# A change to a kernel

A Trainium2 kernel in raw Bass. Each change is traced through the code before it is run; then its result is given, and at the end why.

## The inputs

From the reference program:

~~~python
D_MODEL = 1024
BATCH = 1
SEQ = 512
DEPTH = 1
PLE_DIM = 256
MIX_WIDTH = D_MODEL
ATTN_WIDTH = MIX_WIDTH // 2
CONV_WIDTH = MIX_WIDTH - ATTN_WIDTH
V_DIM = 64
NOPE_DIM = 64
ROPE_DIM = 32
N_ATTN_HEADS = ATTN_WIDTH // V_DIM
Q_RANK = D_MODEL // 4
KV_RANK = D_MODEL // 4
N_CONV_GROUPS = 8
CONV_K = 3
IN_COLS = Q_RANK + KV_RANK + ROPE_DIM + 3 * CONV_WIDTH
D_FF = ((8 * D_MODEL // 3 + 255) // 256) * 256
ROPE_THETA = 10000.0
Q_BLOCK = 128
EPS = 1e-6
DEPTH_2 = 2
CHUNK = 64
N_MIXERS = 2
RET_HEADS = 4
RET_DK = D_MODEL // RET_HEADS
RET_DV = 2 * RET_DK
RET_QK = RET_HEADS * RET_DK
RET_VW = RET_HEADS * RET_DV
ROPE_BASE = 10000.0
ATT_HEADS = 16
ATT_DH = D_MODEL // ATT_HEADS
PAST_CHUNKS = 8
BAND_PAST = PAST_CHUNKS * CHUNK
BAND = (PAST_CHUNKS + 1) * CHUNK
MAX_REL = 256
REL_TABLE = MAX_REL + CHUNK
D_FF_2 = 4 * D_MODEL
_drawn_inputs = setup_inputs
def setup_inputs(seed=0):
    out = dict(first_inputs(seed))
    for name, value in second_inputs(seed + 1).items():
        if name != "x":
            out[name + "_2"] = value
    return out
def setup_inputs(seed=0):
    import zlib
    import numpy as np
    out = dict(_drawn_inputs(seed))
    spreads = {}
    factors = {'ple_norm': 3.065,
     'mix_norm_g_2': 4.024,
     'ret_gn_g_2': 8.0,
     'att_rel_bias_2': 8.0,
     'mlp_norm_g_2': 3.259}
    for name, (base, spread) in spreads.items():
        noise = np.random.default_rng([zlib.crc32(name.encode()), seed]).standard_normal(out[name].shape)
        drawn = base * np.exp(spread * noise) if base else spread * noise
        out[name] = __import__('jax').numpy.asarray(drawn.astype(out[name].dtype))
    for name, factor in factors.items():
        out[name] = (out[name] * factor).astype(out[name].dtype)
    return out
~~~

## The kernel

This version passes the check below. Parts that the changes do not touch are left out, as marked.

~~~python
from contextlib import ExitStack
import concourse.bass as bass
from concourse import mybir
F32 = mybir.dt.float32
F32R = mybir.dt.float32r
I32 = mybir.dt.int32
ALU = mybir.AluOpType
ACT = mybir.ActivationFunctionType
P = 128
S = 512
D = 1024
KD = D // P
CH = 2048
# ... lines 14 to 33 left out
H2 = 16
DH = 64
REL_TABLE = 320
EXT = 640
# ... lines 38 to 51 left out
        self.upto = [sum(groups[:j]) for j in range(len(groups) + 1)]
        self.pair = ((self.groups + 1) // 2, self.groups // 2)
# ... lines 54 to 61 left out
    def chunk(self, j, i=0):
        return Chunk(self, j, i)
    def group(self, pos, i=0):
        return Group(self, pos, i)
class Chunk:
    def __init__(self, ph, j, i):
        self.slot = (ph.chunk0 + j) % 2
# ... lines 69 to 78 left out
class Group:
    def __init__(self, ph, pos, i):
        self.pair = pos % 2
        self.done = ph.group0 + pos + 1 + i * ph.groups
        self.empty = (ph.pair0[self.pair] + pos // 2) * 2 + i * (2 * ph.pair[self.pair])
        self.virgin = isinstance(self.empty, int) and self.empty == 0
    def bank(self, m):
        return 2 * self.pair + m
# ... lines 87 to 89 left out
UKV = Phase(MIX, [4])
UQ = Phase(UKV, [4])
WOUT = Phase(UQ, [1] * 4)
PROJ = Phase(WOUT, [4])
FFN = Phase(PROJ, [1] * 12, 2)
FFN_LAST = Phase(FFN, [1] * 10)
# ... lines 96 to 106 stand in the diff
N_CHUNKS = MLP_B.chunk0 + MLP_B.chunks * MLP_B.iters
class Norm:
    def __init__(self, prev, n, split):
        self.n, self.split = n, split
        self.index = prev.index + 1 if prev else 0
# ... lines 112 to 128 left out
SEMAPHORES = """x_in0 x_in1 p_in rows0_in rows_in pos_in ident_in freq_in kr_in mask_in ext_in ext_out bias_in0
 bias_in1 bias_in2 bias_in3 decay_in ret_tab_in krep_done out_done raw_ready0 raw_ready1 w_hi_ready w_lo_ready group_done
# ... lines 131 to 135 left out
 post_x o_zero ffn_hi ffn_lo ple_x ple_xhi ple_xlo ple_n ple_e
 ret_part ret_tmp ret_qk_hi ret_qk_lo ret_v_hi ret_s ret_sd ret_s_hi ret_s_lo ret_pv ret_o ret_sum
 ret_mean ret_d ret_sq ret_acc ret_var ret_ln ret_rstd ret_ys ret_gate ret_y ret_y_hi ret_y_lo
# ... lines 139 to 145 stand in the diff
        s = {name: ctx.enter_context(nc.semaphore(name)) for name in SEMAPHORES}
        raw_ready = [s["raw_ready0"], s["raw_ready1"]]
        pair_free = [s["pair_free0"], s["pair_free1"]]
# ... lines 149 to 151 left out
        probs_t = nc.alloc_sbuf_tensor_at("probs_t", (P, 8, S), F32R, offset=o_at)
        hn_hi = sb("hn_hi", [P, KD, S], F32R)
        hn_lo = sb("hn_lo", [P, KD, S], F32R)
        hid_at = nc.sbuf_base
        hid_hi = sb("hid_hi", [P, 16, S], F32R)
        hid_lo = sb("hid_lo", [P, 16, S], F32R)
# ... lines 158 to 160 left out
        w_hi = sb("w_hi", [P, 2, CH], F32R)
        w_lo = sb("w_lo", [P, 2, CH], F32R)
        scr = sb("scr", [P, 6, S])
        tab = sb("tab", [P, 2, S])
        aux = sb("aux", [P, 4, S])
# ... lines 166 to 169 left out
        ext = sb("ext", [H2, EXT])
# ... lines 171 to 175 left out
        ps = ctx.enter_context(nc.psum_tensor("ps", [P, 8, S], F32))
# ... lines 177 to 186 left out
        def ukv_parts():
            slot = UKV.chunk0 % 2
# ... lines 189 to 193 left out
        def uq_parts():
            slot = UQ.chunk0 % 2
# ... lines 196 to 218 left out
        class Attention:
            def __init__(self, heads):
                self.heads = heads
            def first(self, h):
                return h == 0
            def rows(self, h):
# ... lines 225 to 245 left out
        EARLY, LATE = (3, 2, 0), (1,)
# ... lines 247 to 254 left out
        class Pair:
            def __init__(self, p):
                self.p, self.group, self.half = p, p // 2, p % 2
                self.slot = 8 * (self.group % 2)
            def rows(self, b):
                return slice(64 * b, 64 * b + 64)
            def qk(self, b):
                q, k, r = self.slot + self.half, self.slot + 2 + self.half, self.rows(b)
                return [(hid_hi[r, q, :], hid_hi[r, k, :]), (hid_hi[r, q, :], hid_lo[r, k, :]),
                        (hid_lo[r, q, :], hid_hi[r, k, :])]
            def v_both(self, b, j):
# ... lines 266 to 274 stand in the diff
                at = b * 1280 + S_OFF[t]
                return sflat[:, at:at + 128 * (t + 1)]
            def score_ps(self, b, t):
                bank, at = {3: ((4, 7), 0), 1: ((4, 7), 0), 2: ((5, 6), 0), 0: ((5, 6), 384)}[t]
                return ps[:, bank[b], at:at + 128 * (t + 1)]
            def trans_ps(self, b, j):
                bank, at = {0: ((4, 7), 0), 1: ((5, 4), 0), 3: ((5, 4), 384), 2: ((6, 6), 256 * b)}[j]
# ... lines 282 to 287 stand in the diff
        def ret_score(j):
            b, at = {0: (4, 0), 1: (5, 0), 3: (5, 384), 2: (6, 0)}[j]
            return ps[:, b, at:at + 512 - 128 * j]
# ... lines 291 to 294 left out
        def _(sp):
            def load(c, src, k):
                if not c.early:
                    sp.wait_ge(s["w_lo_ready"], c.number - 1)
                cols = src.shape[-1]
                dst = raw[:, c.slot, 0:k * cols].rearrange("p (k c) -> p k c", k=k)
                sp.dma_start(dst, src).then_inc(raw_ready[c.slot], 16)
            w_in = T["w_in"][0].rearrange("(k p) c -> p k c", p=P)
            xt = o_buf[:, :, :].rearrange("p (t h) s -> p t (h s)", t=4)
            sp.dma_start(ident[:, :], T["c_ident"]).then_inc(s["ident_in"], 16)
            name, n = GAIN_ROWS[0]
            sp.dma_start(aux[0:n, 1, 0:P], gain_rows(name)).then_inc(s["rows0_in"], 16)
            load(MIX.chunk(0), w_in[:, :, 0:256], KD)
            for half in range(2):
                at = slice(half * 512, half * 512 + 512)
                for t in range(4):
                    sp.dma_start(xt[:, t, at], T["x"][0, t * P:(t + 1) * P, at]).then_inc(s[f"x_in{half}"], 16)
            load(MIX.chunk(1), w_in[:, :, 256:512], KD)
            for name, n in GAIN_ROWS[1:]:
                at = GAIN_AT[name]
                sp.dma_start(aux[at:at + n, 1, 0:P], gain_rows(name)).then_inc(s["rows_in"], 16)
            for half in range(2):
                for n, part in enumerate((1, 2, 0)):
                    at = CONV0 + part * CONV + half * 256
                    load(MIX.chunk(2 + 3 * half + n), w_in[:, :, at:at + 256], KD)
                    if half == 0 and n == 1:
                        sp.wait_ge(s["gains_t"], 2)
                        sp.dma_start(aux[:, 1, :], T["c_causal"]).then_inc(s["mask_in"], 16)
# ... lines 323 to 327 left out
            sp.wait_ge(s["conv_out"], 4)
# ... lines 329 to 333 left out
            sp.dma_start(tab[:, :, :], T["c_ret_rope"]).then_inc(s["ret_tab_in"], 16)
# ... lines 335 to 368 left out
            def load_mlp(ph, layer):
                w1 = T["mlp_w1_2"][layer].rearrange("(k p) (g m c) -> g m p k c", p=P, m=4, c=256)
                w2 = T["mlp_w2_2"][layer].rearrange("(g k p) (m c) -> g m p k c", p=P, k=8, c=256)
                with sp.Fori(0, MLP_GROUPS) as i:
# ... lines 373 to 377 left out
            a_in = T["att_w_in_2"][0].rearrange("(k p) (t g c) -> t g p k c", p=P, t=3, c=256)
            a_out = T["att_w_out_2"][0].rearrange("(g k p) c -> g p k c", p=P, k=2)
            def load_bias(n):
# ... lines 381 to 398 stand in the diff
            for half in range(2):
                sp.wait_ge(s["fin_copied"], 4 * half + 4)
                cols = slice(half * D // 2, half * D // 2 + D // 2)
                sp.dma_start(out[0, :, cols].rearrange("(t p) c -> p t c", p=P), xt[:, :, cols])\
                    .then_inc(s["out_done"], 16)
            sp.wait_ge(s["out_done"], 32)
        @block.gpsimd
        def _(pool):
# ... lines 407 to 417 left out
            pool.dma_start(ext[:, 255:255 + REL_TABLE], T["att_rel_bias_2"][0]).then_inc(s["ext_in"], 16)
            def lo(number, slot):
# ... lines 420 to 434 left out
            first = WOUT.chunk0 + 1
# ... lines 436 to 442 left out
        def _(pe):
            def chunk_ready(c):
                pe.wait_ge(s["w_lo_ready"], c.number + 1)
            def three(o, hi, lo, rhs_hi, rhs_lo, start, stop):
                pe.matmul(o, hi, rhs_hi, start=start, stop=False, skip_group_check=True)
                pe.matmul(o, hi, rhs_lo, start=False, stop=False, skip_group_check=True)
                return pe.matmul(o, lo, rhs_hi, start=False, stop=stop, skip_group_check=True)
            def group_empty(g):
                if not g.virgin:
                    pe.wait_ge(pair_free[g.pair], g.empty)
            def product(c, g, kt, cols, m0, act_hi, act_lo, act_wait=None, ks=None, start=True, stop=True):
                hi = w_hi[:, c.slot, 0:kt * cols].rearrange("p (k c) -> p k c", k=kt)
                lo = w_lo[:, c.slot, 0:kt * cols].rearrange("p (k c) -> p k c", k=kt)
                ks = ks or range(kt)
                if start:
                    group_empty(g)
                for k in ks:
                    if act_wait is not None:
                        act_wait(k)
                    for m in range(2):
                        at = slice((m0 + m) * P, (m0 + m) * P + P)
                        ins = three(ps[:, g.bank(m), :], hi[:, k, at], lo[:, k, at],
                                    act_hi[:, k, :], act_lo[:, k, :], start and k == ks[0], stop and k == ks[-1])
                if stop:
                    ins.then_inc(s["group_done"], 1)
            def normed(norm):
                return lambda k: pe.wait_ge(s["norm_lo"], norm.out0 + k + 1)
            def stat(norm):
                pe.wait_ge(s["norm_acc"], norm.acc0 + norm.n - 1)
                if norm.index:
                    pe.wait_ge(s["norm_ln"], norm.index)
                pe.matmul(ps[:, 7, :], ones[:, :], ssq, start=True, stop=True).then_inc(s["norm_stat"], 1)
# ... lines 475 to 479 left out
            def stat_at(norm, at):
                return lambda k: stat(norm) if k == at else None
# ... lines 482 to 484 left out
            pe.transpose(ps[:, 6, 0:n0], aux[0:n0, 1, 0:P], ident[0:n0, 0:n0]).then_inc(s["gains_t"], 1)
# ... lines 486 to 526 left out
            hi = w_hi[:, c.slot, :].rearrange("p (k t c) -> p k t c", k=2, t=2)
            lo = w_lo[:, c.slot, :].rearrange("p (k t c) -> p k t c", k=2, t=2)
            pe.wait_ge(s["norm_lo"], N_KV.out0 + 2)
            for n in range(2):
# ... lines 531 to 537 left out
                ins.then_inc(s["group_done"], 1)
            for n in range(2):
# ... lines 540 to 546 left out
                ins.then_inc(s["group_done"], 1)
            c = UQ.chunk(0)
            chunk_ready(c)
            hi = w_hi[:, c.slot, :].rearrange("p (k c) -> p k c", k=2)
            lo = w_lo[:, c.slot, :].rearrange("p (k c) -> p k c", k=2)
# ... lines 552 to 608 left out
            for m in range(2):
# ... lines 610 to 615 left out
                product(WOUT.chunk(m), WOUT.group(m), KD, 256, 0, hn_hi, hn_lo, conv_wait, range(4, 8), stop=False)
# ... lines 617 to 657 left out
            def token_major(c, g, halfway=None):
                hi = w_hi[:, c.slot, :].rearrange("p (k c) -> p k c", k=KD)
                lo = w_lo[:, c.slot, :].rearrange("p (k c) -> p k c", k=KD)
# ... lines 661 to 669 left out
                ins.then_inc(s["group_done"], 1)
# ... lines 671 to 679 left out
            def head(h, first=False):
# ... lines 681 to 708 left out
                for n in (4, 5):
                    chunk_ready(RET.chunk(n, h))
                    product(RET.chunk(n, h), RET.group(n, h), KD, 256, 0, hn_hi, hn_lo,
                            sum_hook(h) if n == 4 else None)
                for n in range(4):
# ... lines 714 to 716 left out
                    product(c, RET.group(6 + n, h), 4, 512, 2 * (n % 2), hid_hi[:, 12:16, :],
                            hid_lo[:, 12:16, :],
                            (lambda k: pe.wait_ge(s["ret_y_lo"], h * 4 + k + 1)) if n == 0 else None)
            head(0, first=True)
            with pe.Fori(1, RH) as h:
                head(h)
            def mlp(ph, norm, base):
# ... lines 724 to 733 stand in the diff
                                (lambda k: pe.wait_ge(s["mlp_lo"], base + i * 8 + k + 1)) if m == 0 else None)
                body(0, first=True)
                with pe.Fori(1, MLP_GROUPS) as i:
                    body(i)
            mlp(MLP_A, N_MLPA, 0)
            def pair_scores(p, tiles):
                a = PAIRS[p]
                if tiles is EARLY and a.half == 0:
                    pe.wait_ge(s["att_in_lo"], a.group * 4 + 4)
                for t in tiles:
                    if tiles is LATE:
# ... lines 745 to 747 left out
                    elif p and t == 2:
                        pe.wait_ge(s["two_o"], 2 * p)
# ... lines 750 to 777 left out
            def token_quarter(c, g, t):
                hi = w_hi[:, c.slot, :].rearrange("p (k c) -> p k c", k=KD)
                lo = w_lo[:, c.slot, :].rearrange("p (k c) -> p k c", k=KD)
# ... lines 781 to 783 left out
                at = slice(t * P, t * P + P)
                for k in range(KD):
                    ins = three(o, hn_hi[:, k, at], hn_lo[:, k, at], hi[:, k, :], lo[:, k, :], k == 0, k == KD - 1)
                if t == 3:
                    ins.then_inc(s["group_done"], 1)
            def att_quarter(j, n):
                kind, four = ATT_ORDER[j]
                c, g = ATT.chunk(j), ATT.group(ATT.upto[j])
                if n == 0:
                    chunk_ready(c)
                if kind == "v":
                    token_quarter(c, g, n)
# ... lines 796 to 803 stand in the diff
            product(ATT.chunk(0), ATT.group(0), KD, 256, 0, hn_hi, hn_lo, normed(N_ATT))
            stat_columns(N_ATT)
            stat(N_ATT)
            chunk_ready(ATT.chunk(1))
            product(ATT.chunk(1), ATT.group(1), KD, 256, 0, hn_hi, hn_lo)
            for quarter in range(ATT_QUARTERS):
                p, phase = pair_at(quarter)
                if 0 <= p < ATT_PAIRS:
                    if phase == 0:
                        pair_scores(p, EARLY)
                    if phase == 1:
                        pair_scores(p, LATE)
# ... lines 816 to 831 left out
        def _(act):
            def split(c):
                act.wait_ge(raw_ready[c.slot], c.loads)
                if not c.early:
                    act.wait_ge(s["group_done"], c.two_before)
                act.activation(w_hi[:, c.slot, :], raw[:, c.slot, :], ACT.Copy).then_inc(s["w_hi_ready"], 1)
            def group_ready(g):
                act.wait_ge(s["group_done"], g.done)
            def copy_out(g, m, dst, func=ACT.Copy):
                act.activation(dst, ps[:, g.bank(m), :], func).then_inc(pair_free[g.pair], 1)
            def square(norm, t, src, into=sq):
                if t == 0:
                    if norm.index:
                        act.wait_ge(s["norm_stat"], norm.index)
# ... lines 846 to 851 left out
            def rsqrt_columns(nth, dim):
# ... lines 853 to 856 left out
                act.activation(r_col[:, 0:4], r_col[:, 0:4], ACT.Exp, scale=-0.5).then_inc(s["col_r"], 1)
            def rsqrt(norm, dim, r=r_bc):
                act.wait_ge(s["norm_stat"], norm.index + 1)
                act.activation(r, ps[:, 7, :], ACT.Ln, scale=1.0 / dim, bias=eps[:, 0:1])\
                    .then_inc(s["norm_ln"], 1)
                act.wait_ge(s["norm_ln"], norm.index + 1)
                act.activation(r, r, ACT.Exp, scale=-0.5).then_inc(s["norm_r"], 1)
            def hi_tile(norm, t, dst):
                act.wait_ge(s["norm_tmp"], norm.out0 - N_MIX.split + t + 1)
                act.activation(dst, tmp[:, t % 2, :], ACT.Copy).then_inc(s["norm_hi"], 1)
            def gained_hi(norm, t, at):
                act.activation(hn_hi[:, t, :], x[:, t, :], ACT.Copy, scale=gain(*at)).then_inc(s["norm_hi"], 1)
# ... lines 869 to 880 left out
            act.activation(gains[:, 0:n0], ps[:, 6, 0:n0], ACT.Copy).then_inc(s["gains_ready"], 1)
# ... lines 882 to 884 left out
            for f in range(KD):
                act.wait_ge(s["x_t"], f + 1)
                act.activation(x[:, f, :], ps[:, 4 + f % 4, :], ACT.Copy).then_inc(s["x_copied"], 1)
# ... lines 888 to 896 left out
            act.activation(kr_dst[:, :, 64:128], kr_raw, ACT.Copy).then_inc(s["kr_hi"], 1)
# ... lines 898 to 900 left out
            act.activation(gains[:, n0:], ps[:, 6, n0:N_GAINS], ACT.Copy).then_inc(s["gains_ready"], 1)
# ... lines 902 to 907 left out
            act.activation(tab[:, 1, :], aux[:, 2, :], ACT.Sin).then_inc(s["sin_done"], 1)
            act.activation(tab[:, 0, :], aux[:, 2, :], ACT.Sin, scale=0.5).then_inc(s["sin_done"], 1)
# ... lines 910 to 923 left out
            act.activation(hid_hi[64:96, 4, :], aux[64:96, 0, :], ACT.Copy).then_inc(s["krope_hi"], 1)
# ... lines 925 to 931 left out
            for c, parts in ((UKV.chunk(0), ukv_parts()), (UQ.chunk(0), uq_parts())):
                act.wait_ge(raw_ready[c.slot], c.loads)
                act.wait_ge(s["group_done"], c.two_before)
# ... lines 935 to 955 left out
            for r in range(2):
                act.wait_ge(s["q_rope"], r + 1)
                act.activation(hid_hi[:, 2 + r, :], tmp[:, r, :], ACT.Copy).then_inc(s["qr_hi"], 1)
            for h in range(H1):
                g = UQ.group(2 + h // 4)
                group_ready(g)
                act.activation(hn_hi[0:NOPE, h, :], ps[64 * (h % 2):64 * (h % 2) + 64, g.bank(h % 4 // 2), :],
                               ACT.Copy).then_inc(s["q_nope_hi"], 1)
# ... lines 964 to 971 left out
            def prob_hi(a, h):
                if not a.first(h):
                    act.wait_ge(s["att_pv"], h)
                for j, done in K_ORDER:
                    act.wait_ge(s["att_t"], h * 4 + done)
                    act.activation(a.pt(0, j), a.trans_ps(j), ACT.Copy).then_inc(s["att_hi"], 1)
            def empty_out(a, h):
                act.wait_ge(s["att_pv"], h + 1)
                act.activation(o_buf[a.rows(h), h // 2, :], a.out_ps(h), ACT.Copy).then_inc(s["att_o"], 1)
# ... lines 981 to 1004 left out
            for m, following in enumerate((WOUT.chunk(2), WOUT.chunk(3), PROJ.chunk(0), None)):
# ... lines 1006 to 1013 left out
                if m == 1:
                    for f in range(2):
                        act.wait_ge(s["p_t"], f + 1)
                        act.activation(hid_hi[:, f, :], ps[:, 4 + f, :], ACT.Copy).then_inc(s["p_hi"], 1)
            copy_e(0)
            rsqrt(N_POST, D)
            split(FFN.chunk(0))
            copy_e(1)
            for t in range(KD):
# ... lines 1023 to 1026 left out
                if t in (1, 3):
                    copy_e(2 + t // 2)
                if t == 4:
# ... lines 1030 to 1035 stand in the diff
                    if ph is FFN and j == 0:
                        if not first:
                            act.preload_act_table_set("natural_log_exp_and_others")
                        if first:
# ... lines 1040 to 1047 stand in the diff
                    for m in range(2):
                        act.wait_ge(pair_free[gate.pair], gate.freed(m))
                        act.activation(sq[:, m, :], sq[:, m, :], ACT.Silu).then_inc(s["ffn_silu"], 1)
                    if j or not first:
                        split(ph.chunk(2 * j + 2, i))
                    group_ready(up)
                    split(ph.chunk(2 * j + 3, i))
# ... lines 1055 to 1060 stand in the diff
                    split(FFN.chunk(10 + m, i))
                    if i == 0:
                        for t in (2 * m, 2 * m + 1):
                            square(N_PLE, t, e_buf[:, t, :], aux[:, 0:2, :])
            gate_up(FFN_LAST, 0, 16, 3)
            act.preload_act_table_set("natural_log_exp_and_others")
            for m in range(4):
                g = FFN_LAST.group(6 + m)
                group_ready(g)
# ... lines 1070 to 1076 left out
            for t in range(KD):
                act.wait_ge(s["ple_x"], 2 * t + 2)
                act.activation(hn_hi[:, t, :], x[:, t, :], ACT.Copy).then_inc(s["ple_xhi"], 1)
# ... lines 1080 to 1101 left out
            act.dma_start(aux[:, :, :], T["c_decay"]).then_inc(s["decay_in"], 16)
            act.preload_act_table_set("natural_log_exp_and_others")
            def tokens_hi(g, slot, sem):
                group_ready(g)
                for t in range(4):
                    half = slice((t % 2) * 256, (t % 2) * 256 + 256)
                    act.activation(hid_hi[:, slot + t // 2, half], ps[:, g.bank(t // 2), half], ACT.Copy,
                                   scale=r_col[:, t:t + 1]).then_inc(sem, 1)
            def head(h, first=False):
# ... lines 1111 to 1133 left out
                for d in range(4):
                    act.wait_ge(s["ret_pv"], h * 4 + d + 1)
                    act.activation(o_buf[:, d, :], ps[:, 4 + d, :], ACT.Copy).then_inc(s["ret_o"], 1)
# ... lines 1137 to 1147 left out
                act.activation(rstd[:, :], rstd[:, :], ACT.Exp, scale=-0.5).then_inc(s["ret_rstd"], 1)
                act.preload_act_table_set("silu_and_others")
                for n in range(2):
# ... lines 1151 to 1158 left out
                    for t in (2 * n, 2 * n + 1):
                        act.wait_ge(s["ret_y"], h * 4 + t + 1)
                        act.activation(hid_hi[:, 12 + t, :], o_buf[:, t, :], ACT.Copy).then_inc(s["ret_y_hi"], 1)
# ... lines 1162 to 1164 left out
            head(0, first=True)
            with act.Fori(1, RH) as h:
                head(h)
# ... lines 1168 to 1178 stand in the diff
                            act.wait_ge(pair_free[g.pair], g.freed(t))
                            act.activation(tmp[:, t, :], sq[:, t, :], ACT.Square).then_inc(s["mlp_sq"], 1)
                        for t in range(2):
                            act.wait_ge(s["mlp_sq"], base + i * 8 + 2 * m + t + 1)
                            act.activation(hid_hi[:, 2 * m + t, :], tmp[:, t, :], ACT.Copy)\
# ... lines 1184 to 1187 left out
                up(0, first=True)
# ... lines 1189 to 1209 left out
            def take(j):
                kind, four = ATT_ORDER[j]
                g, slot = ATT.group(ATT.upto[j]), 8 * (four % 2)
                if kind == "v":
                    group_ready(g)
                    for t in range(4):
                        at = slice((t % 2) * 256, (t % 2) * 256 + 256)
                        act.activation(token_parts(four, t)[0], ps[:, g.bank(t // 2), at].rearrange("p (h c) -> p h c", h=4),
                                       ACT.Copy, scale=r_col[:, t:t + 1]).then_inc(s["att_in_hi"], 1)
                elif kind != "o":
                    for m in range(2):
                        act.wait_ge(pair_free[g.pair], g.freed(m))
                        act.activation(hid_hi[:, slot + 2 * "qk".index(kind) + m, :], att_tmp[m], ACT.Copy)\
                            .then_inc(s["att_in_hi"], 1)
# ... lines 1224 to 1231 left out
            def pair_exps(p, b):
                a = PAIRS[p]
                act.wait_ge(s["two_nmx"], 2 * p + b + 1)
                for t in range(4):
                    col = slice(4 * b + t, 4 * b + t + 1)
                    act.activation(a.score_sb(b, t), a.score_sb(b, t), ACT.Exp, bias=nmx[:, col],
                                   accum_out=sm[:, col]).then_inc(s["two_exp"], 1)
            def pair_prob_hi(p, b):
                if p or b:
                    act.wait_ge(s["two_pv"], 2 * p + b)
                for j, done in T_ORDER[b]:
                    act.wait_ge(s["two_t"], 8 * p + 4 * b + done)
# ... lines 1244 to 1282 stand in the diff
            for f in range(KD):
                act.wait_ge(s["fin_t"], f + 1)
                dst = o_buf[:, :, :].rearrange("p (t h) s -> p t (h s)", t=4)[:, :, f * P:(f + 1) * P]
                act.activation(dst, ps[:, f, :].rearrange("p (t c) -> p t c", t=4), ACT.Copy)\
                    .then_inc(s["fin_copied"], 1)
        @block.vector
        def _(dve):
# ... lines 1290 to 1297 left out
            def low(norm, name, src, base, slot):
                hi_ap, lo_ap = base
                dve.wait_ge(s["norm_r"], norm.index + 1)
# ... lines 1301 to 1311 left out
            def gained_lo(norm, t, at):
                dve.wait_ge(s["norm_hi"], norm.out0 + t + 1)
                dve.scalar_tensor_tensor(hn_lo[:, t, :], x[:, t, :], gain(*at), hn_hi[:, t, :].bitcast(F32),
                                         ALU.mult, ALU.subtract).then_inc(s["norm_lo"], 1)
# ... lines 1316 to 1319 left out
            def tokens_lo(g, slot, sem, before):
# ... lines 1321 to 1328 left out
            def scaled(g, m, dst, r=r_bc):
                dve.tensor_tensor(dst, ps[:, g.bank(m), :], r, ALU.mult).then_inc(pair_free[g.pair], 1)
            def group_ready(g):
                dve.wait_ge(s["group_done"], g.done)
            def add_to(g, m, dst):
                dve.tensor_tensor(dst, ps[:, g.bank(m), :], dst, ALU.add).then_inc(pair_free[g.pair], 1)
# ... lines 1335 to 1368 left out
            dve.wait_ge(s["norm_r"], N_MIX.index + 1)
# ... lines 1370 to 1377 left out
            dve.memset(ext[:, 0:255], 0.0).then_inc(s["ext_built"], 1)
            dve.memset(ext[:, 255 + REL_TABLE:], 0.0).then_inc(s["ext_built"], 1)
# ... lines 1380 to 1389 left out
            dve.tensor_tensor(aux[64:96, 0, :], ps[0:32, 4, :], tab[0:32, 0, :], ALU.mult).then_inc(s["krope"], 1)
# ... lines 1391 to 1409 left out
            dve.tensor_tensor(hid_lo[64:96, 4, :], aux[64:96, 0, :], hid_hi[64:96, 4, :].bitcast(F32),
                              ALU.subtract).then_inc(s["krope_lo"], 1)
            for half in range(2):
# ... lines 1413 to 1427 left out
                done = half * 6
                for tap in range(3):
                    for m in range(2):
# ... lines 1431 to 1434 left out
                        else:
                            dve.wait_ge(s["conv"], done + 2 * tap + m - 1)
# ... lines 1437 to 1487 left out
            def masked_scores(a, h):
# ... lines 1489 to 1495 left out
                four = slice(4 * (h % 2), 4 * (h % 2) + 4)
                dve.tensor_scalar(nmx[:, four], mx[:, four], -1.0, None, ALU.mult).then_inc(s["att_nmx"], 1)
            def probabilities(a, h):
                four = slice(4 * (h % 2), 4 * (h % 2) + 4)
# ... lines 1500 to 1552 left out
            def ffn(ph, i, g_hid, kt, next_norm=None):
                for j in range(kt // 2):
                    gate, up = ph.group(2 * j, i), ph.group(2 * j + 1, i)
                    done = g_hid + 2 * j
# ... lines 1557 to 1725 left out
            def mlp(ph, norm, base, next_norm, next_gain):
                dve.wait_ge(s["norm_r"], norm.index + 1)
# ... lines 1728 to 1756 left out
            for h in range(4):
                dve.memset(aux[0:64, h, 448:512], MASKED).then_inc(s["mask_set"], 1)
            mlp(MLP_A, N_MLPA, 0, N_ATT, ("mix_norm_g_2", 8))
            dve.wait_ge(s["norm_r"], N_ATT.index + 1)
            def scale(j):
                kind, four = ATT_ORDER[j]
                if kind in "qk":
                    g = ATT.group(ATT.upto[j])
                    group_ready(g)
                    before = four * 4 + 2 * "qk".index(kind)
                    if before:
                        dve.wait_ge(s["att_in_lo"], before)
                    for m in range(2):
                        dve.scalar_tensor_tensor(att_tmp[m], ps[:, g.bank(m), :],
                                                 DH ** -0.5 if kind == "q" else 1.0, r_bc, ALU.mult, ALU.mult)\
                            .then_inc(pair_free[g.pair], 1)
            def take(j):
                kind, four = ATT_ORDER[j]
                slot = 8 * (four % 2)
                if kind == "v":
                    g = ATT.group(ATT.upto[j])
                    for t in range(4):
                        at = slice((t % 2) * 256, (t % 2) * 256 + 256)
                        hi_part, lo_part = token_parts(four, t)
                        dve.wait_ge(s["att_in_hi"], four * 8 + 4 + t // 2 * 2 + 2)
                        ins = dve.scalar_tensor_tensor(lo_part, ps[:, g.bank(t // 2), at].rearrange("p (h c) -> p h c", h=4),
                                                       r_col[:, t:t + 1], hi_part.bitcast(F32), ALU.mult, ALU.subtract)
                        if t % 2:
                            ins.then_inc(pair_free[g.pair], 1)
                elif kind != "o":
                    at = 2 * "qk".index(kind)
                    for m in range(2):
                        dve.wait_ge(s["att_in_hi"], four * 8 + at + m + 1)
                        dve.tensor_tensor(hid_lo[:, slot + at + m, :], att_tmp[m],
                                          hid_hi[:, slot + at + m, :].bitcast(F32), ALU.subtract)\
                            .then_inc(s["att_in_lo"], 1)
            def add_out(j, parts):
                if ATT_ORDER[j][0] == "o":
                    for n in parts:
                        g = ATT.group(ATT.upto[j] + n)
                        group_ready(g)
                        for m in range(2):
                            add_to(g, m, x[:, 2 * n + m, :])
# ... lines 1800 to 1802 left out
            def pair_masked(p, tiles):
                a = PAIRS[p]
                if tiles is EARLY:
                    for b in range(2):
                        dve.wait_ge(s[f"bias_in{2 * a.half + b}"], a.group * 32 + 32)
                for t in tiles:
                    for b in range(2):
                        dve.wait_ge(s["two_s"], 8 * p + MASK_AT[t, b])
                        col = 4 * b + t
                        dve.tensor_tensor_reduce(a.score_sb(b, t), a.score_ps(b, t), a.bias(b, t), 1.0, FMIN, ALU.add,
                                                 ALU.max, mx[:, col:col + 1]).then_inc(s["two_mx"], 1)
            def pair_negated(p, b):
                dve.wait_ge(s["two_mx"], 8 * p + MASK_AT[1, b])
                four = slice(4 * b, 4 * b + 4)
                dve.tensor_scalar(nmx[:, four], mx[:, four], -1.0, None, ALU.mult).then_inc(s["two_nmx"], 1)
            def pair_probabilities(p, b):
                four = slice(4 * b, 4 * b + 4)
                dve.wait_ge(s["two_exp"], 8 * p + 4 * b + 4)
                dve.reciprocal(rs[:, four], sm[:, four]).then_inc(s["two_rs"], 1)
                dve.wait_ge(s["two_rs"], 2 * p + b + 1)
                for t in range(4):
                    col = 4 * b + t
                    score = PAIRS[p].score_sb(b, t)
                    dve.tensor_scalar(score, score, rs[:, col:col + 1], None, ALU.mult).then_inc(s["two_p"], 1)
            def pair_prob_lo(p, b):
                a = PAIRS[p]
                for j, done in T_ORDER[b]:
                    dve.wait_ge(s["two_hi"], 8 * p + 4 * b + done)
                    dve.tensor_tensor(a.pt(1, j), a.trans_ps(b, j), a.pt(0, j).bitcast(F32), ALU.subtract)\
                        .then_inc(s["two_lo"], 1)
            def pair_sum(p, b):
                here = PAIRS[p].rows(b)
                dve.wait_ge(s["two_shift"], 2 * p + b + 1)
                if b == 0 and p:
                    dve.wait_ge(s["two_ohi"], p)
                dve.tensor_tensor(o_sum[here, :], PAIRS[p].out_ps(b)[here, :], o_shift[here, :], ALU.add)\
                    .then_inc(s["two_o"], 1)
# ... lines 1840 to 1878 stand in the diff
                    for t in (2 * n - 2, 2 * n - 1):
                        gained_lo(N_MLPB, t, ("mlp_norm_g_2", 8 + t))
            for t in (6, 7):
                gained_lo(N_MLPB, t, ("mlp_norm_g_2", 8 + t))
            all_sums(N_MLPB)
            mlp(MLP_B, N_MLPB, MLP_GROUPS * 8, N_FINAL, None)
            dve.wait_ge(s["norm_r"], N_FINAL.index + 1)
# ... lines 1886 to 1896 left out
    half = ROPE // 2
# ... lines 1898 to 1911 left out
def kernel(**inputs):
# ... lines 1913 to 1920 left out
    for name, value in given.items():
        a = _np.ascontiguousarray(value)
        arrays[f"in_{name}"] = a
        tensors[name] = nc.dram_tensor(f"in_{name}", a.shape, _mybir.dt.from_np(a.dtype),
                                       kind="ExternalInput").ap()
# ... lines 1926 to 1929 left out
~~~

## The check

Each version is built for the chip and then run in the instruction-level simulator with its race detector on. The run must end, and the outputs must be finite and agree with the reference within bounds. A version can fail by a data race, a semaphore race, a deadlock, NaN or inf, wrong values, a read of memory that it has not written, or a refusal by the build. The simulator fills memory that was never written with NaN and refuses most reads of bytes that still belong to an earlier tile. The race detector takes semaphore waits and drains, with what follows from them, as order. Queue order serves between TensorE's matmuls and transposes, except in the row-tile case below; on another engine it does not order a compute instruction's write after an earlier compute instruction's read, whatever the distance. It also counts as data races, when nothing orders them, two engines on one PSUM bank and 32-partition quadrant, reads included; two matmuls from different row tiles of one tiling mode into one bank and quadrant; and two Pool instructions in which different Q7 cores both read or both write the same 16 partitions, the cores being counted from each operand's start partition. A wait on an engine's compute instruction covers its earlier compute instructions. Most reads of SBUF or PSUM bytes last written under another tensor's name are refused, padding included.

## Change 1, to the kernel above

~~~diff
--- before.py
+++ after.py
@@ -96,11 +96,12 @@
 GATE = Phase(FFN_LAST, [1] * 4)
 RET = Phase(GATE, [1, 1, 1, 1, 1, 1, 2, 2], RH)
 MLP_A = Phase(RET, [1] * 8, MLP_GROUPS)
-ATT_ORDER = [(kind, g) for kind, g in zip("qkvqkvqkvoqkvooo", (0, 0, 0, 1, 1, 1, 2, 2, 2, 0, 3, 3, 3, 1, 2, 3))]
+ATT_ORDER = [(kind, g) for kind, g in zip("qkvqkvqkvqkvoooo", (0, 0, 0, 1, 1, 1, 2, 2, 2, 3, 3, 3, 0, 1, 2, 3))]
 ATT = Phase(MLP_A, [4 if kind == "o" else 1 for kind, _ in ATT_ORDER])
 ATT_PAIRS = H2 // 2
+BIAS_AFTER = (6, 8, 9, 11, 12, 14)
 ATT_QUARTERS = 4 * (len(ATT_ORDER) - 2)
-ATT_FIRST, ATT_EVERY = 5, 6
+ATT_FIRST, ATT_EVERY = 3, 6
 def pair_at(quarter):
     return divmod(quarter - ATT_FIRST, ATT_EVERY) if quarter >= ATT_FIRST else (-1, -1)
 MLP_B = Phase(ATT, [1] * 8, MLP_GROUPS)
@@ -139,7 +140,7 @@
  two_s two_mx two_nmx two_exp two_rs two_p two_t two_hi two_lo two_pv two_shift two_o two_ohi two_olo
  mlp_sq mlp_hi mlp_lo att_in_hi att_in_lo tab_scaled ffn_silu ffn_part fin_tmp fin_t fin_copied""".split()
 def build(nc, T, out):
-    ext_rows = nc.dram_tensor("ext_rows", (H2, P, EXT), F32, kind="Internal").ap()
+    ext_rows = nc.dram_tensor("ext_rows", (H2, 64, EXT), F32, kind="Internal").ap()
     with ExitStack() as ctx:
         def sb(name, shape, dt=F32):
             return ctx.enter_context(nc.sbuf_tensor(name, shape, dt))
@@ -266,9 +267,14 @@
                 at = (2 * self.half + b) * P
                 return token_values(self.group, j)[:, at:at + P]
             def pt(self, lo, j):
-                return probs_t[:, 4 * lo + j, 0:512 - 128 * j]
-            def out(self, ap):
-                return ap[:, self.slot + 6 + self.half, :]
+                at = 1280 * lo + (0, 512, 896, 1152)[j]
+                return probs_flat[:, at:at + 512 - 128 * j]
+            def out(self, lo):
+                if self.group < 2:
+                    return (hid_hi, hid_lo)[lo][:, self.slot + 6 + self.half, :]
+                if self.p == 4:
+                    return probs_t[:, 5 + lo, :]
+                return (hn_hi, hn_lo)[lo][:, self.p, :]
             def bias(self, b, t):
                 return aux[:, 2 * self.half + b, 512 - 128 * (t + 1):]
             def score_sb(self, b, t):
@@ -282,6 +288,7 @@
                 return ps[:, bank[b], at:at + 512 - 128 * j]
             def out_ps(self, b):
                 return ps[:, 5 + b, :]
+        probs_flat = probs_t[:, :, :].rearrange("p a b -> p (a b)")
         PAIRS = [Pair(p) for p in range(ATT_PAIRS)]
         att_tmp = (rstd[:, :], att_tmp1[:, :])
         o_sum, o_shift = tab[:, 0, :], tab[:, 1, :]
@@ -381,18 +388,18 @@
                 if n >= 4:
                     sp.wait_ge(s["two_mx"], 8 * ((n - 4) // 2) + 8)
                 for q0, width in ((0, 448), (64, 512)):
-                    rows = ext_rows[n].rearrange("q e -> (q e)")[0:P * (EXT - 1)].rearrange("(q e) -> q e", e=EXT - 1)
-                    sp.dma_start(aux[q0:q0 + 64, n % 4, 0:width], rows[q0:q0 + 64, 127:127 + width])\
+                    rows = ext_rows[n].rearrange("q e -> (q e)")[0:64 * (EXT - 1)].rearrange("(q e) -> q e", e=EXT - 1)
+                    sp.dma_start(aux[q0:q0 + 64, n % 4, 0:width], rows[:, 127 - q0:127 - q0 + width])\
                         .then_inc(s[f"bias_in{n % 4}"], 16)
             for j, (kind, g) in enumerate(ATT_ORDER):
                 load(ATT.chunk(j), a_out[g] if kind == "o" else a_in["qkv".index(kind), g], 2 if kind == "o" else KD)
                 if j == 1:
-                    sp.wait_ge(s["ext_out"], 16)
+                    sp.wait_ge(s["ext_out"], H2 * 16)
                     sp.wait_ge(s["mask_set"], 4)
                     for n in range(4):
                         load_bias(n)
-                if j in (6, 8, 9, 11, 12, 14):
-                    pair = 2 + (6, 8, 9, 11, 12, 14).index(j)
+                if j in BIAS_AFTER:
+                    pair = 2 + BIAS_AFTER.index(j)
                     load_bias(2 * pair)
                     load_bias(2 * pair + 1)
             load_mlp(MLP_B, 1)
@@ -724,10 +731,9 @@
                 def body(i, first=False):
                     for m in range(4):
                         chunk_ready(ph.chunk(m, i))
+                        waits = {0: normed(norm), 1: stat_at(norm, 3)}
                         product(ph.chunk(m, i), ph.group(m, i), KD, 256, 0, hn_hi, hn_lo,
-                                normed(norm) if first and m == 0 else None)
-                        if first and m == 0:
-                            stat(norm)
+                                waits.get(m) if first else None)
                     for m in range(4):
                         chunk_ready(ph.chunk(4 + m, i))
                         product(ph.chunk(4 + m, i), ph.group(4 + m, i), 8, 256, 0, hid_hi, hid_lo,
@@ -796,8 +802,15 @@
                 elif kind == "o":
                     if n == 0:
                         pe.wait_ge(s["two_olo"], 2 * four + 2)
-                    out = slice(8 * (four % 2) + 6, 8 * (four % 2) + 8)
-                    product(c, ATT.group(ATT.upto[j] + n), 2, 1024, 2 * n, hid_hi[:, out, :], hid_lo[:, out, :])
+                    g = ATT.group(ATT.upto[j] + n)
+                    hi, lo = (ap[:, c.slot, :].rearrange("p (k c) -> p k c", k=2) for ap in (w_hi, w_lo))
+                    group_empty(g)
+                    for k, a in enumerate(PAIRS[2 * four:2 * four + 2]):
+                        for m in range(2):
+                            at = slice((2 * n + m) * P, (2 * n + m) * P + P)
+                            ins = three(ps[:, g.bank(m), :], hi[:, k, at], lo[:, k, at], a.out(0), a.out(1),
+                                        k == 0, k == 1)
+                    ins.then_inc(s["group_done"], 1)
                 else:
                     product(c, g, KD, 256, 0, hn_hi, hn_lo, None, range(2 * n, 2 * n + 2), n == 0, n == 3)
             chunk_ready(ATT.chunk(0))
@@ -1030,6 +1043,9 @@
                     split(FFN.chunk(1))
             for t in range(2, KD):
                 square(N_FFN, t, x[:, t, :])
+            def spread_ext(n):
+                act.dma_start(ext_rows[n], ext[n:n + 1, :].unsqueeze(1).to_broadcast([1, 64, EXT]))\
+                    .then_inc(s["ext_out"], 16)
             def gate_up(ph, i, g_hid, pairs, first=False):
                 for j in range(pairs):
                     gate, up = ph.group(2 * j, i), ph.group(2 * j + 1, i)
@@ -1040,8 +1056,6 @@
                             split(ph.chunk(2))
                             rsqrt(N_FFN, D)
                             act.wait_ge(s["ext_built"], 3)
-                            act.dma_start(ext_rows, ext[:, :].unsqueeze(1).to_broadcast([H2, P, EXT]))\
-                                .then_inc(s["ext_out"], 16)
                         else:
                             rsqrt(N_PLE, D, rstd[:, :])
                         act.preload_act_table_set("silu_and_others")
@@ -1055,6 +1069,9 @@
                     for m in range(2):
                         act.wait_ge(s["ffn_part"], g_hid + 2 * j + m + 1)
                         act.activation(hid_hi[:, 2 * j + m, :], tmp[:, m, :], ACT.Copy).then_inc(s["ffn_hi"], 1)
+                    if ph is FFN:
+                        for n in range(2):
+                            spread_ext(8 * i + 2 * j + n)
             for i in range(2):
                 gate_up(FFN, i, i * 8, 4, first=i == 0)
                 for m in range(4):
@@ -1168,11 +1185,11 @@
             def mlp(ph, norm, base, next_norm, next_gain):
                 def up(i, first=False):
                     for m in range(4):
-                        if first and m == 0:
-                            rsqrt(norm, D)
                         g = ph.group(m, i)
                         group_ready(g)
                         split(ph.chunk(m + 2, i))
+                        if first and m == 0:
+                            rsqrt(norm, D)
                         if m:
                             act.wait_ge(s["mlp_lo"], base + i * 8 + 2 * m)
                         for t in range(2):
@@ -1244,39 +1261,48 @@
                     act.activation(PAIRS[p].pt(0, j), PAIRS[p].trans_ps(b, j), ACT.Copy).then_inc(s["two_hi"], 1)
             def pair_shift(p, b):
                 act.wait_ge(s["two_pv"], 2 * p + b + 1)
-                if p or b:
-                    act.wait_ge(s["two_o"], 2 * p + b)
+                if p:
+                    act.wait_ge(s["two_o"], 2 * p - 1 + b)
                 here, there = PAIRS[p].rows(b), PAIRS[p].rows(1 - b)
                 act.activation(o_shift[here, :], PAIRS[p].out_ps(b)[there, :], ACT.Copy).then_inc(s["two_shift"], 1)
             def pair_out_hi(p):
-                a = PAIRS[p]
-                if a.group >= 2:
-                    act.wait_ge(s["group_done"], ATT.group(ATT.upto[ATT_ORDER.index(("o", a.group - 2))] + 3).done)
+                if p == 5:
+                    act.wait_ge(s["group_done"], ATT.group(ATT.upto[ATT_ORDER.index(("v", 3))]).done)
                 act.wait_ge(s["two_o"], 2 * p + 2)
-                act.activation(a.out(hid_hi), o_sum, ACT.Copy).then_inc(s["two_ohi"], 1)
-            for quarter in range(ATT_QUARTERS + 1):
+                act.activation(PAIRS[p].out(0), o_sum, ACT.Copy).then_inc(s["two_ohi"], 1)
+            def next_split(quarter):
+                j = 1 + quarter // 4
+                group_ready(ATT.group(ATT.upto[j + 1] - 1))
+                split(ATT.chunk(j + 2) if j < 14 else MLP_B.chunk(0))
+            for quarter in range(ATT_FIRST, ATT_FIRST + ATT_EVERY * ATT_PAIRS):
                 p, phase = pair_at(quarter)
                 j = 1 + quarter // 4
-                if quarter % 4 == 0 and 1 < j < 15:
-                    group_ready(ATT.group(ATT.upto[j + 1] - 1))
-                    split(ATT.chunk(j + 2) if j < 14 else MLP_B.chunk(0))
-                if phase == 1 and 0 < p < ATT_PAIRS:
+                even = p % 2 == 0
+                if phase == 0 and p and p != 6:
                     pair_out_hi(p - 1)
-                if 0 <= p < ATT_PAIRS:
-                    if phase == 1:
-                        pair_exps(p, 0)
-                        pair_exps(p, 1)
-                    if phase == 3:
-                        pair_prob_hi(p, 0)
-                    if phase == 4:
-                        pair_prob_hi(p, 1)
-                    if phase == 5:
-                        pair_shift(p, 0)
-                        pair_shift(p, 1)
-                        if p == ATT_PAIRS - 1:
-                            pair_out_hi(p)
-                if quarter % 4 == 0 and 1 < j < 15:
-                    take(j)
+                if phase == 1:
+                    if even:
+                        group_ready(ATT.group(ATT.upto[j]))
+                        take(j)
+                    pair_exps(p, 0)
+                    pair_exps(p, 1)
+                if phase == 3:
+                    pair_prob_hi(p, 0)
+                    if p == 6:
+                        pair_out_hi(5)
+                    next_split(quarter - 2 if even else quarter)
+                if phase == 4:
+                    pair_prob_hi(p, 1)
+                    if not even:
+                        take(1 + (quarter - 1) // 4)
+                if phase == 5:
+                    pair_shift(p, 0)
+                    pair_shift(p, 1)
+                    if even:
+                        next_split(quarter)
+                        take(j)
+            pair_out_hi(ATT_PAIRS - 1)
+            next_split(52)
             gained_x(N_MLPB, [ATT.group(ATT.groups - n) for n in (4, 3, 2, 1)], "mlp_norm_g_2", 8, MLP_B.chunk(1))
             mlp(MLP_B, N_MLPB, MLP_GROUPS * 8, N_FINAL, None)
             rsqrt(N_FINAL, D)
@@ -1840,39 +1866,50 @@
             def pair_out_lo(p):
                 a = PAIRS[p]
                 dve.wait_ge(s["two_ohi"], p + 1)
-                dve.tensor_tensor(a.out(hid_lo), o_sum, a.out(hid_hi).bitcast(F32), ALU.subtract)\
+                dve.tensor_tensor(a.out(1), o_sum, a.out(0).bitcast(F32), ALU.subtract)\
                     .then_inc(s["two_olo"], 1)
+            def add_quarter(quarter):
+                if quarter >= 0:
+                    add_out(2 + quarter // 4, (quarter % 4,))
             dve.wait_ge(s["mask_set"], 4)
-            for quarter in range(ATT_QUARTERS):
+            for quarter in range(ATT_FIRST, ATT_FIRST + ATT_EVERY * ATT_PAIRS):
                 p, phase = pair_at(quarter)
                 j = 1 + quarter // 4
-                if quarter % 4 == 0 and j > 1:
-                    scale(j)
-                if 0 <= p < ATT_PAIRS:
-                    if phase == 0:
-                        pair_masked(p, EARLY)
-                    if phase == 1:
-                        pair_masked(p, LATE)
-                        pair_negated(p, 0)
-                        pair_negated(p, 1)
-                        if p:
-                            pair_out_lo(p - 1)
-                    if phase == 2:
-                        pair_probabilities(p, 0)
-                        pair_probabilities(p, 1)
-                    if phase == 3:
-                        pair_prob_lo(p, 0)
-                    if phase == 4:
-                        pair_prob_lo(p, 1)
-                    if phase == 5:
-                        pair_sum(p, 0)
-                        pair_sum(p, 1)
-                        if p == ATT_PAIRS - 1:
-                            pair_out_lo(p)
-                if quarter % 4 == 0 and j > 1:
+                even = p % 2 == 0
+                if phase != 1 and phase != 4:
+                    add_quarter(quarter - 1)
+                if phase == 0:
+                    pair_masked(p, EARLY)
+                if phase == 1:
+                    pair_masked(p, LATE)
+                    pair_negated(p, 0)
+                    pair_negated(p, 1)
+                    if p and p != 6:
+                        pair_out_lo(p - 1)
                     take(j)
-                if quarter and j + (quarter % 4 != 0) < 15:
-                    add_out(1 + (quarter + 3) // 4, ((quarter - 1) % 4,))
+                    add_quarter(quarter - 1)
+                if phase == 2:
+                    pair_probabilities(p, 0)
+                if phase == 3:
+                    if not even:
+                        scale(j)
+                    pair_prob_lo(p, 0)
+                    if p == 6:
+                        pair_out_lo(5)
+                    pair_probabilities(p, 1)
+                if phase == 4:
+                    pair_prob_lo(p, 1)
+                    if not even:
+                        take(1 + (quarter - 1) // 4)
+                    add_quarter(quarter - 1)
+                if phase == 5:
+                    if even:
+                        scale(j)
+                    pair_sum(p, 0)
+                    pair_sum(p, 1)
+            pair_out_lo(ATT_PAIRS - 1)
+            for quarter in range(ATT_FIRST + ATT_EVERY * ATT_PAIRS - 1, ATT_QUARTERS - 4):
+                add_quarter(quarter)
             for n in range(4):
                 add_out(15, (n,))
                 if n:
~~~

### Trace

1. Hunks in order.
- Constants: `ATT_ORDER` puts every `o` last, adds `BIAS_AFTER` with the same tuple, and sets `ATT_FIRST` 5 to 3.
- `ext_rows` has 64 rows per head instead of 128.
- `pt` is packed into `probs_flat`. `out(lo)` goes to hid for groups 0 and 1, `probs_t[:, 5 + lo]` for pair 4, and hn slots 5, 6, 7 for the rest.
- Bias loads use a shifted view, and `ext_out` is waited to 256.
- PE `mlp`: the stat moves into product m=1. PE `o` is written out by hand.
- ACT: `spread_ext` makes sixteen DMAs. `rsqrt` comes after the first split in `mlp`. The attention loop is rebuilt, and `pair_shift` waits are lowered.
- DVE: the attention loop is rebuilt, with `add_quarter` and a tail.

2. Bias contents. The flat view steps 639, so `rows[q, c]` is ext column c-q of row q. Old: column 127+w-(q0+q). New: 127-q0+w-q, the same number. Extremes are 0 (q0=64, q=63, w=0) and 574. All fit 640, and row 63 ends before 64*639.

3. Do the spreads cover all heads? `8 * i + 2 * j + n` with i 0..1, j 0..3, n 0..1 gives 0..15, each adding 16, so 256 equals `H2 * 16`. The wait takes the full total, so no partial count can satisfy it. `act.wait_ge(s["ext_built"], 3)` precedes the first one.

4. Is the spread legal? Source is `[1, 64, EXT]`, destination `ext_rows[n]` is [64, EXT]: equal element counts but unequal rank. A builder that compares shapes strictly would refuse. No printed line settles it, and the Trainium skill does not say. It stays as a risk.

5. Order of projections: j=0..11 are q,k,v for groups 0..3, then o0..o3 at 12..15. PE runs j=2+q//4, judging by `ATT_QUARTERS` of 56 and `add_quarter`; its loop body is left out. Pair p occupies quarters 3+6p..8+6p, so pair 7 is 45..50.

6. DVE scale/take. p=0: take(2) at 4, scale(3) at 8. p=1: take(3) at 10, scale(4) at 12, take(4) at 13. p=2: take(5) at 16, scale(6) at 20. p=3: take(6) at 22, scale(7) at 24, take(7) at 25. Then 8 at 28, 9 at 32/34, 10 at 36/37, 11 at 40. Later values of j are `o`, where both do nothing. `scale` waits `att_in_lo` 4, 6, 8, each already produced by the previous take.

7. ACT takes: 2 at quarter 4, 3 at 8, 4 at 13, 5 at 16, and so on, in q,k,v order, so `att_in_hi` counts match `four * 8 + ...`. Take(3) at 8 waits `freed`, from DVE scale(3), which stands before `pair_sum`. DVE's sum needs `two_shift`, issued before ACT's take. No cycle.

8. ACT splits: chunk 4 at 6, 5 at 8, 6 at 12, 7 at 18, 8 at 20, 9 at 24, 10 at 30, 11 at 32, 12 at 36, 13 at 42, 14 at 44, 15 at 48, then MLP_B chunk 0 from `next_split(52)`. PE wants them at 8, 12, 16, 20, and so on to 52, so each is issued ahead. Each split waits for the group two before.

9. Bank pairs: PE at 12 (v1) needs q1 freed, done by scale(3) at 8. PE at 41 (o0, n=1) needs v3 freed by DVE take(11) at 40. PE at 42 needs o0 n=0 added, which DVE does at the start of 41. `add_quarter` covers 40..49 inside the loop. The tail `range(50, 52)` covers 50 and 51, and `add_out(15, ...)` follows. Nothing is skipped or doubled.

10. Bias loads: pair 2 after chunk 6 waits `two_mx` 8 (quarter 4), wanted at 15. Pair 5 after chunk 11 waits 32 (quarter 22); load 11 needs chunk 9 (24); wanted at 33. Pair 7 after chunk 14 waits 48 (34) and chunk 12 (36); wanted at 45. All arrive without a loop of waits.

11. Packed probabilities: offsets 0, 512, 896, 1152 end at 1280, and the second set ends at 2560, exactly five rows of 512. Pair 4's output uses rows 5 and 6, so no overlap. It is read under the same tensor name.

12. Can hn be overwritten while projections read it? Pair 4 avoids hn. Pair 5 has `act.wait_ge(s["group_done"], ...("v", 3)...)`, placed at quarter 42, after PE finishes v3 at 39. Pairs 6 and 7 follow on ACT behind that wait. `pair_out_lo` waits `two_ohi`, which carries it to hn_lo.

13. Can MLP_B's normalised writes overtake o3, which reads hn slots 6 and 7? Slots 6 and 7 are rewritten from x tiles 6 and 7, final only after o3's fourth group is added. Slot 5 belongs to o2, already finished. The body of `gained_x` is left out, but the data dependence gives the order.

14. Lowered shift wait: `o_shift[rows(b)]` was last read by `pair_sum(p-1, b)`, whose count is 2p-1+b. That equals the new wait. Shift(p,1) reads bank 6 while sum(p,0) reads bank 5.

15. DVE writes `o_sum` in `pair_sum(p, 0)` after reading it in `pair_out_lo(p - 1)`: queue order alone would not serve. `pair_probabilities` waits on DVE's own later `two_rs`, covering the read. For p=6 the read is at phase 3, and `pair_probabilities(p, 1)` follows it. The ACT reader is covered by `two_ohi`, p.

16. Moving probabilities(p,1) behind prob_lo(p,0): prob_lo(p,0) needs only b=0 transposes, which need the first four `two_p`. PE's waits are left out, but counts remain in b order.

17. MLP stat: ACT needs `norm_stat` after m=0's group. PE gives it in m=1 at k=3, needing chunk 1, split before `up`, and a bank pair already drained. Bank 7 is outside pairs 0..3. `three` in the new `o` starts k=0 and stops k=1 in separate banks.

18. Weighing: no race, bad count or cycle appears. The riskiest new access is the hn storage of pair 5, closed by the v3 `group_done` wait. The remaining doubts are the rank of the spread DMA and left-out PE waits. The forecast is a pass.

Verdict before the run: it passes the check (chance of passing: 77 in 100).

### Result

The version passed the check. It also gave the right result on a Trainium2 chip.

## Why change 1 passed

A near version failed with a data race:

~~~text
RaceCondition: Single-core race (core 0)
WRITE(hn_hi) without proper synchronization with prior op READ(hn_hi) which is PE instruction #8016, but this WRITE is only synchronized with PE instructions through #8010.
Prior Instruction I-7515 :  PE Matmult out=[dt.float32@ps_set+1536:[[4096, 128], [1, 512]]] in=[dt.float32r@hn_hi_set+512:[[4096, 128], [1, 512]], dt.float32r@w_lo_set+384:[[4096, 128], [1, 128]]] start_tensor_calc=False stop_tensor_calc=False tile_size=(128, 128) tile_position=(0, 0) 
[cut]
~~~

From that version to this one:

~~~diff
--- before.py
+++ after.py
@@ -275,5 +275,5 @@
                 if self.p == 4:
                     return probs_t[:, 5 + lo, :]
-                return (hn_hi, hn_lo)[lo][:, self.p - 5, :]
+                return (hn_hi, hn_lo)[lo][:, self.p, :]
             def bias(self, b, t):
                 return aux[:, 2 * self.half + b, 512 - 128 * (t + 1):]
~~~

`out(0)` and `out(1)` store pairs 5 to 7 in `hn_hi` and `hn_lo`. These hold the projection input first and later MLP_B's input, which is `x` times the gain. The tightest point is o3, which reads pairs 6 and 7 for all four groups while `gained_hi` may already refill early slots from finished x tiles.

Here `[:, self.p, :]` puts them in slots 6 and 7. `add_to(g, m, x[:, 2 * n + m, :])` completes those x tiles only at n = 3, whose `group_done` covers every o3 read. Slot 5 is read by o2, already finished.

The near version's `self.p - 5` put pair 6 in slot 1. The message's read fits o3 at n = 1, m = 1, k = 0: `hn_hi_set+512` is slot 1, `w_lo_set+384` is (2n + m) * 128, and `ps_set+1536` is bank 3. It is #8016, the sixth matmul after #8010, which fits the last of group n = 0. The write is ordered only that far. The writer is not named; likely it is `gained_hi` for t = 1, whose x tile is complete after n = 0. The rule, that the write must be ordered after the earlier read, comes from the message.

The trace in hindsight. The forecast was right. Step 13 decided it, naming the refill of slots 6 and 7 and o3's fourth group; step 12 covers the projection reads.

Step 17 says "Bank 7 is outside pairs 0..3": `pos % 2` gives pairs 0 and 1, banks 0..3. Step 6 says each wait is "already produced by the previous take": `scale(6)` waits for 8, produced by `take(4)`; `take(5)` is v and does not increment `att_in_lo`. Step 13 calls MLP_B's writes normalised: `gained_hi` and `gained_lo` write `x` times the gain only, which does not change its argument.

The result settles the spread DMA doubt in step 4: it builds. Step 16 rested on left-out PE waits, step 13 partly on the left-out `gained_x` body, and step 17 on the left-out split of chunk 1. Step 18 names pair 5's v3 wait as riskiest; the near version broke on the refill that step 13 treats.

To carry over. When attention outputs are parked in slots of a buffer that the next phase refills tile by tile, check each slot's last reader against the event that allows its refill. Slots 6 and 7 wait for the last o3 group, while slot 1 is free to be refilled after the first.
